# A change to a kernel

A Trainium2 kernel in Tile. Each change is traced through the code before it is run; then its result is given, and at the end why.

## The inputs

From the reference program:

~~~python
D_MODEL = 2048
BATCH = 1
SEQ = 512
DEPTH = 1
HEAD_DIM = 128
N_HEADS = D_MODEL // HEAD_DIM
N_HEADS_A = N_HEADS // 2
N_HEADS_B = N_HEADS - N_HEADS_A
WIDTH_A = N_HEADS_A * HEAD_DIM
WIDTH_B = N_HEADS_B * HEAD_DIM
DIL_CONFIGS = ((128, 1), (512, 4), (2048, 16))
DIL_BLOCK = 128
NSA_KV_GROUPS = 2
NSA_HPG = N_HEADS_B // NSA_KV_GROUPS
KV_WIDTH_B = NSA_KV_GROUPS * HEAD_DIM
CMP_BLOCK = 32
CMP_STRIDE = 16
CMP_HIDDEN = 2 * HEAD_DIM
SEL_BLOCK = 64
SEL_TOP_N = 16
SEL_FORCED_LOCAL = 2
SEL_Q_CHUNK = 64
FORCE_BONUS = 1.0e3
WIN_SIZE = 512
WIN_BLOCK = 128
N_GATES = 3
FFN_HIDDEN = -(-(8 * D_MODEL) // (3 * 256)) * 256
RMS_EPS = 1e-6
NEG_INF = -1e30
COL_SIZES = (WIDTH_A, WIDTH_A, WIDTH_A,
             WIDTH_B,
             KV_WIDTH_B, KV_WIDTH_B,
             KV_WIDTH_B, KV_WIDTH_B,
             KV_WIDTH_B, KV_WIDTH_B,
             N_HEADS_B * N_GATES)
P_IN = sum(COL_SIZES)
kernel_name = "hybrid_dilated_nsa_swiglu_block"
def setup_inputs(seed: int = 0) -> dict:
    key = jax.random.key(seed)
    ks = jax.random.split(key, 20)
    f32 = jnp.float32
    nrm = lambda k, shape, fan_in: jax.random.normal(k, shape, f32) * (fan_in ** -0.5)
    gain = lambda k, shape: 1.0 + 0.02 * jax.random.normal(k, shape, f32)
    return {
        "x": jax.random.normal(ks[0], (BATCH, SEQ, D_MODEL), f32),
        "norm1_g": gain(ks[1], (DEPTH, D_MODEL)),
        "w_in": nrm(ks[2], (DEPTH, D_MODEL, P_IN), D_MODEL),
        "cmp_pe_k": 0.1 * jax.random.normal(ks[3], (DEPTH, CMP_BLOCK, HEAD_DIM), f32),
        "cmp_w1_k": nrm(ks[4], (DEPTH, CMP_BLOCK * HEAD_DIM, CMP_HIDDEN), CMP_BLOCK * HEAD_DIM),
        "cmp_w2_k": nrm(ks[5], (DEPTH, CMP_HIDDEN, HEAD_DIM), CMP_HIDDEN),
        "cmp_pe_v": 0.1 * jax.random.normal(ks[6], (DEPTH, CMP_BLOCK, HEAD_DIM), f32),
        "cmp_w1_v": nrm(ks[7], (DEPTH, CMP_BLOCK * HEAD_DIM, CMP_HIDDEN), CMP_BLOCK * HEAD_DIM),
        "cmp_w2_v": nrm(ks[8], (DEPTH, CMP_HIDDEN, HEAD_DIM), CMP_HIDDEN),
        "grp_norm_a": gain(ks[9], (DEPTH, WIDTH_A)),
        "grp_norm_b": gain(ks[10], (DEPTH, WIDTH_B)),
        "w_out": nrm(ks[11], (DEPTH, WIDTH_A + WIDTH_B, D_MODEL), WIDTH_A + WIDTH_B),
        "norm2_g": gain(ks[12], (DEPTH, D_MODEL)),
        "w_gate": nrm(ks[13], (DEPTH, D_MODEL, FFN_HIDDEN), D_MODEL),
        "w_up": nrm(ks[14], (DEPTH, D_MODEL, FFN_HIDDEN), D_MODEL),
        "w_down": nrm(ks[15], (DEPTH, FFN_HIDDEN, D_MODEL), FFN_HIDDEN),
        "final_g": gain(ks[16], (D_MODEL,)),
    }
def setup_inputs(seed=0):
    import zlib
    import numpy as np
    out = dict(_drawn_inputs(seed))
    spreads = {}
    factors = {'norm1_g': 2.71,
     'cmp_pe_k': 8.0,
     'grp_norm_a': 15.389,
     'grp_norm_b': 15.802,
     'norm2_g': 5.2,
     'final_g': 8.433,
     'cmp_pe_v': 3.109}
    for name, (base, spread) in spreads.items():
        noise = np.random.default_rng([zlib.crc32(name.encode()), seed]).standard_normal(out[name].shape)
        drawn = base * np.exp(spread * noise) if base else spread * noise
        out[name] = __import__('jax').numpy.asarray(drawn.astype(out[name].dtype))
    for name, factor in factors.items():
        out[name] = (out[name] * factor).astype(out[name].dtype)
    return out
~~~

## The kernel

This version passes the check below. Parts that the changes do not touch are left out, as marked.

~~~python
import math
from collections import deque
from contextlib import ExitStack
import numpy as np
import concourse.bass as bass
import concourse.tile as tile
from concourse import mybir
from concourse._compat import with_exitstack
F32 = mybir.dt.float32
F32R = mybir.dt.float32r
AF = mybir.ActivationFunctionType
OP = mybir.AluOpType
S = 512
D = 2048
KB = D // 128
# ... lines 16 to 23 left out
OWN = tuple(range(3, FB - 1, 2))
MID = (0, 2)
END = (1, 3)
PASS2 = tuple(8 * b + a for a in range(8) for b in range(2))
# ... lines 28 to 38 left out
MH, ML, WH, WL = 32, 32, 16, 16
W1_AFTER = {"ks": (1, 2), "kw": (2, 3), "vs": (3, 2), "vw": (3, 0)}
SK = 6
NC = KB - 2 * SK
FIRST = {"C": 0, "P5": 4, "P1": 6, "P2": 8, "P6": 10, "P7": 12, "P3": 14, "P4": 16}
PLACES = {"P5": 0, "P1": 2, "P2": 4, "P6": 6, "C": 8, "P7": 12, "P3": 14, "P4": 16}
PAIR = 18
K_ORDER = [k for b in range(0, SK, 2) for k in (b, b + 1, SK + b, SK + b + 1)] + list(range(2 * SK, KB))
def plan():
    p = [("c", u) for u in range(8)]
    n = 0
    for name in ("ks", "kw", "vs", "vw"):
        for half in range(2):
            p.append(("in", name, 0, half))
            for _ in range(W1_AFTER[name][half]):
                p.append(("w1", n))
# ... lines 55 to 59 left out
    for half in (1, 0):
        p += [("out", nb, half) for nb in (range(KB) if half else PASS2)]
# ... lines 62 to 67 left out
def block_kernel(ctx: ExitStack, tc: tile.TileContext, xt, xn, xr, wst, wpr, wdn, smalls, wg, w2c, bias, ident_in, gfb, out):
# ... lines 69 to 72 left out
    base = ctx.enter_context(tc.tile_pool(name="base", bufs=1))
    wp = ctx.enter_context(tc.tile_pool(name="wp", bufs=1))
    ps = ctx.enter_context(tc.tile_pool(name="ps", bufs=1, space=bass.MemoryType.PSUM))
    scp = ctx.enter_context(tc.tile_pool(name="scp", bufs=1, space=bass.MemoryType.DRAM))
    def placed(pool, n, at, **kw):
        return pool.tile([128, n + 64], F32R, **kw)[:, at:at + n]
# ... lines 79 to 90 left out
    def plain(x):
        if x.shape[-1] == 256:
            return x.rearrange("p (j s) -> p j s", s=2)
        return x.rearrange("p (h j s) -> p h j s", h=2, s=2)
# ... lines 95 to 98 left out
    def both(x, n):
        return x.rearrange("p (s j) -> p j s", s=2)[:, :n // 2, :]
    def in_turn64(x):
        return x.rearrange("p (s j) -> p j s", s=2)
    def rows(x, m):
        return x.rearrange("p (n j s) -> p n j s", n=m, s=2)
    def row_pairs(x):
        return x.rearrange("p n (s j) -> p n j s", s=2)
# ... lines 107 to 115 stand in the diff
    for _ in range(9):
        pe.matmul(warm[:, :128], ones, ones, start=True, stop=True)
    raws = {}
    state = {"load": 0, "split": 0, "small": True}
    adding = {}
    done_heads = set()
    ob = scp.tile([128, KB * S], F32, name="ob")
    LA = 4
# ... lines 124 to 131 left out
    first_units = [k // 2 for k in K_ORDER[::2]] + list(range(KB // 2, pairs[0]))
    first_out = units.index(("out", 0, 1))
    loads = [(u, wst[u], None) for u in first_units]
    for i, u in enumerate(pairs):
        a11, a12, ca, a21, a22, cb = (wpr[i, :, 128 * a:128 * b] for a, b in (
            (0, SK), (SK, 2 * SK), (2 * SK, KB), (KB, KB + SK), (KB + SK, KB + 2 * SK), (KB + 2 * SK, 2 * KB)))
# ... lines 138 to 144 left out
    for u in range(first_out, n_units):
        if u == first_out + 1:
            loads.append((("ob", 14), 14, None))
        i = {10: 0, 11: 2, 12: 4, 13: 6}.get(u - first_out)
        if i is not None:
            loads.append((("ob", i), i, None))
        loads.append((u, wst[u - n_pairs], None))
# ... lines 152 to 167 left out
    def load_to(n):
        while state["load"] < min(n, len(loads)):
            key, src, more = loads[state["load"]]
            kind = key[0] if isinstance(key, tuple) else None
# ... lines 172 to 180 left out
            if tag == "rawh":
                half_of_[key] = halves.popleft()
                t = rest["ffn"].tile([128, 1024 + MH], F32, tag=half_of_[key], name="raw")[:, :1024]
# ... lines 184 to 193 left out
            elif kind == "ob":
                n_ = 1 if src in (6, 14) else 2
                sp.dma_start(t[:, :S * n_], ob[:, S * src:S * src + S * n_])
            elif isinstance(src, tuple):
# ... lines 198 to 212 left out
    def release(key):
        del raws[key]
        if tag_of[key] == "rawh":
            halves.append(half_of_.pop(key))
# ... lines 217 to 220 left out
    def wsplit(n, even):
# ... lines 222 to 224 left out
        at = MH if even else WH
        return ring[n][:, at:at + 1024], ring[n][:, at + 1024:at + 2048]
    class Job:
# ... lines 228 to 230 left out
        def first(self):
# ... lines 232 to 240 left out
            act.activation(self.h, self.src(), AF.Copy)
# ... lines 242 to 248 left out
    for i, u in enumerate(first_units):
        for k in range(2):
            jobs.append(Job(half_of(u, k), load=lambda i=i: load_to(i + 1), even=True, done=(u,) if k else ()))
# ... lines 252 to 265 left out
    def mm3(o, wh, wl, mh, ml, start, stop):
        pe.matmul(o, wh, mh, start=start, stop=False)
        pe.matmul(o, wh, ml, start=False, stop=False)
        pe.matmul(o, wl, mh, start=False, stop=stop)
    def mm3t(o, wh, wl, mh, ml, start, stop):
        mm3(plain(o), wh, wl, in_turn(mh), in_turn(ml), start, stop)
    def at(i, f):
        turns.setdefault(i, []).append(f)
    class Both(Job):
        def first(self):
            self.h, self.l = wsplit(self.n, self.even)
            for k in range(2):
                c = slice(512 * k, 512 * k + 128 * NC)
                act.activation(self.h[:, c], self.src()[:, c], AF.Copy, scale=(1.0, -1.0)[k])
# ... lines 280 to 289 left out
    class Part(Job):
        def first(self):
            self.h, self.l = (x[:, :128 * SK] for x in wsplit(self.n, self.even))
            act.activation(self.h, self.src(), AF.Copy)
# ... lines 294 to 307 left out
    for u in pairs:
        pair_at[u] = now_at
        js = {"P5": Part(raw_of(u, "Y")), "P1": Part(raw_of(u, "A11")), "P2": Part(raw_of(u, "A12")),
              "P6": Part(raw_of(u, "Y")), "C": Both(lambda u=u: raws[u, "C"], done=((u, "C"),)),
              "P7": Part(raw_of(u, "X"), done=((u, "X"),)), "P3": Part(raw_of(u, "Y"), done=((u, "Y"),)),
              "P4": Part(raw_of(u, "A22"), done=((u, "A22"),))}
        places = FIRST if u == pairs[0] else PLACES
        for name in places:
# ... lines 316 to 321 left out
            at(t - lead, j.first)
            at(t - lead + 1, j.second)
        at(now_at + (4 if u == pairs[0] else -1), plus(u, "A11"))
        at(now_at + (8 if u == pairs[0] else 6), plus(u, "A12"))
# ... lines 326 to 329 left out
    for i, j in enumerate(outs):
# ... lines 331 to 333 left out
        at(now_at - lead, j.first)
        at(now_at - (3 if i == 0 else min(lead, 2)), j.second)
# ... lines 336 to 373 left out
    class Rsqrt:
        def __init__(self, cols, width, eps=None, tag="misc", sums=None):
# ... lines 376 to 383 left out
            rs = base.tile([128, 8, 8], F32, tag="rs", name="rs", bufs=2)
# ... lines 385 to 398 left out
    class Spread:
        def __init__(self, col, on_act=False):
            self.n = col.shape[-1]
            self.r = base.tile([128, 512], F32, tag="r", name="r", bufs=2)
            for t in range(self.n):
                r = self.r[:, 128 * t:128 * t + 128]
                if on_act:
                    act.activation(r, ident, AF.Copy, scale=col[:, t:t + 1])
                else:
                    dve.tensor_scalar(r, ident, col[:, t:t + 1], None, op0=OP.mult)
        def __call__(self, copy=True, tag="misc", bufs=1, order=lambda o, i: (o, i)):
# ... lines 410 to 416 left out
            act.activation(o, i, AF.Copy)
            return self.r
    def to_plain(o, i):
        return plain(o), in_turn(i)
# ... lines 421 to 424 left out
    def split_act(i, src, gain):
        act.activation(ah[:, i, :], src, AF.Copy, scale=gain)
        dve.scalar_tensor_tensor(al[:, i, :], src, gain, ah[:, i, :].bitcast(F32), op0=OP.mult,
# ... lines 428 to 432 left out
    acc = ap_.tile([128, 2, S], F32, name="acc")
    cmp_ = ExitStack()
    cp = cmp_.enter_context(tc.tile_pool(name="cmp", bufs=1))
    xs = cp.tile([128, KB, S], F32, tag="kvs", name="xs")
    wgt = cp.tile([128, S], F32, tag="xa", name="wgt")[:, :KB * 24].rearrange("p (k c) -> p k c", k=KB)
    w2 = base.tile([128, S], F32, tag="r", name="w2", bufs=2).rearrange("p (a b) -> p a b", a=4)
# ... lines 439 to 444 left out
    for x, at_ in (("h", MH), ("l", ML)):
        t = placed(ap_, 3 * SK * 256, at_, name="t" + x).rearrange("p (n k c) -> p n k c", n=3, k=SK)
        for n, name in enumerate(("T2", "T3", "T4")):
            tn[name + x] = t[:, n]
    def tmp(name="tmp"):
        return ap_.tile([128, S], F32, tag="tmp", name=name, bufs=3)
    act.dma_start(sm, smalls)
    LO, HI = slice(0, 256), slice(256, 512)
    t1d = scp.tile([128, SK, 256], F32, name="t1d")
    td = {(x, n): scp.tile([128, 2, 256], F32, name=f"td{x}{n}") for x in ("T2", "T3", "T4") for n in range(2, SK, 2)}
# ... lines 455 to 462 left out
    act.activation(minus[:, :SK], sm[:, SM_G1 + SK:SM_G1 + 2 * SK], AF.Copy, scale=-1.0)
# ... lines 464 to 467 left out
    def row_load(tag, r, c):
        if tag == "r":
            t = base.tile([128, S], F32, tag="r", name="xrow", bufs=2)
        else:
            t = cp.tile([128, 2 * S if tag == "xb" else S], F32, tag=tag, name="xrow", bufs=1 if tag == "xb" else 2)
# ... lines 473 to 478 left out
    def terms_of(n):
        u, v = xs[:, n:n + 2, :], xs[:, SK + n:SK + n + 2, :]
        parts = ("T3", u[:, :, HI]), ("T2", v[:, :, HI]), ("T4", v[:, :, LO])
        def gain():
            for k in range(2):
                act.activation(u[:, k, :], u[:, k, :], AF.Copy, scale=sm[:, SM_G1 + n + k:SM_G1 + n + k + 1])
# ... lines 485 to 487 left out
        def high(k):
            act.activation(tn[parts[k][0] + "h"][:, n:n + 2, :], parts[k][1], AF.Copy)
        def low(k):
            h, l = (tn[parts[k][0] + x][:, n:n + 2, :] for x in "hl")
# ... lines 492 to 534 left out
        for tag, first_, then_, r, c in ROWS:
            if j == first_:
                row_load(tag, r, c)
        for tag, first_, then_, r, c in ROWS:
# ... lines 539 to 596 left out
    def t_load(n):
        t = cp.tile([128, 2 * S], F32, tag="xb", name="xb")
        back_in["T3"], back_in["T2"], back_in["T4"] = (x.rearrange("p (k c) -> p k c", k=2) for x in (
            t[:, :S], t[:, S:], cp.tile([128, S], F32, tag="xa", name="xa")))
# ... lines 601 to 651 left out
    def w1_unit(n):
# ... lines 653 to 657 left out
        for k in range(2):
            h, l = next_half()
            for a in range(2):
                q = 4 * i + 2 * k + a
                v, r = divmod(q, 16)
                wh, wl = h[:, 256 * a:256 * a + 256], l[:, 256 * a:256 * a + 256]
                pe.matmul(plain(p[:, :256]), kvs[:, s, v, r, :, :, :], in_turn(wh), start=(q == 0), stop=False,
                          skip_group_check=True)
                pe.matmul(plain(p[:64, :256]), kvs[:, s, v, r, 0, :, :], in_turn(wl), start=False, stop=(q == 31),
                          skip_group_check=True)
# ... lines 668 to 900 left out
    def step():
        if aux and aux[0][0]() and bank_in(t_use, T_GAP):
            t_use.append(hk[0])
# ... lines 904 to 932 left out
    def head_done(i, grp):
        def f(p):
            last = i % 8 == 7
            busy["o"] = hk[0] + 7
            if last:
                def put():
                    if "pairs" not in rest:
                        defer(1, put)
                    else:
                        i, gain = (7 if grp else 15), sm[:, (SM_GA, SM_GB)[grp] + 7:(SM_GA, SM_GB)[grp] + 8]
                        act.activation(lanes(ah[:, i, :]), turned(p), AF.Copy, scale=gain)
                        for c in (LO, HI):
                            dve.scalar_tensor_tensor(lanes(al[:, i, c]), turned(p[:, c]), gain, lanes(ah[:, i, c]).bitcast(F32),
# ... lines 946 to 948 left out
            else:
                out = []
                def copy():
                    out.append(base.tile([128, S], F32, tag="r", name="ost", bufs=2))
                    act.activation(lanes(out[0]), turned(p), AF.Copy)
                    act.dma_start(ob[:, S * i:S * i + S], out[0])
                    done_heads.add(i)
                defer(2, copy)
            def square():
# ... lines 958 to 962 left out
                t = out[0] if not last else base.tile([128, S], F32, tag="r", name="ost", bufs=2)
# ... lines 964 to 969 left out
    live = {}
# ... lines 971 to 978 left out
    def pmm(o, wh, wl, mh, ml, start, stop):
        o, mh, ml = plain(o), in_turn(mh), in_turn(ml)
        pe.matmul(o, wh, mh, start=start, stop=False, skip_group_check=True)
        pe.matmul(o, wh, ml, start=False, stop=False, skip_group_check=True)
        pe.matmul(o, wl, mh, start=False, stop=stop, skip_group_check=True)
    xterm = {"P1": tuple(a[:, 0:SK, LO] for a in (ah, al)), "P2": tuple(a[:, SK:2 * SK, LO] for a in (ah, al)),
             "P3": tuple(a[:, SK:2 * SK, HI] for a in (ah, al)), "P5": tuple(a[:, 0:SK, HI] for a in (ah, al))}
    for name, t in (("P4", "T4"), ("P6", "T2"), ("P7", "T3")):
        xterm[name] = tuple(tn[t + x] for x in "hl")
    def pair(u, names, finish_a, finish_b):
# ... lines 989 to 991 left out
        tl = {}
        def bank(key, tag):
            b[key] = ps.tile([128, 512], F32, tag=tag, name=key, bufs=1 if tag == "misc" else 2)
        def copy(key, o, p):
            def f():
                if key not in tl:
                    room()
                    tl[key] = tmp("t" + key)
                    live[u, key] = True
                act.activation(tl[key][:, o], p, AF.Copy)
            return f
        def add(key, o, p):
            return lambda: dve.tensor_tensor(tl[key][:, o], tl[key][:, o], p, op=OP.add)
        def prod(name, o, new):
            th, tl_ = xterm[name]
            for h in range(2):
                i = slot_()
                j = wide[pair_at[u] + places[name]]
                for k in range(SK // 2 * h, SK // 2 * h + SK // 2):
                    c = slice(128 * k, 128 * k + 128)
                    pmm(o, j.h[:, c], j.l[:, c], th[:, k, :], tl_[:, k, :], new and k == 0, k == SK - 1)
        every = slice(0, 512)
        places = FIRST if u == pairs[0] else PLACES
        def classical(a, new):
            j = wide[pair_at[u] + places["C"]]
            for n in range(4):
                slot_()
                for k in range(NC // 2 * (n % 2), NC // 2 * (n % 2) + NC // 2):
                    c = slice(512 * (n // 2) + 128 * k, 512 * (n // 2) + 128 * k + 128)
                    pmm(b[a if n < 2 else "G"], j.h[:, c], j.l[:, c], ah[:, 2 * SK + k, :], al[:, 2 * SK + k, :],
                        (n == 2 or new and n == 0) and k == 0, k == NC - 1)
        if places is FIRST:
            bank("H", "sc")
            bank("G", "misc")
            classical("H", True)
            later(0, copy("b", every, b["G"]))
        bank("F", "proj")
        prod("P5", b["F"][:, HI], True)
        later(0, (add if places is FIRST else copy)("b", HI, b["F"][:, HI]))
        bank("E", "proj")
        prod("P1", b["E"][:, LO], True)
        later(0, copy("a", LO, b["E"][:, LO]))
        prod("P2", b["F"][:, LO], False)
        prod("P6", b["E"][:, LO], False)
        later(0, copy("a", HI, b["E"][:, LO]))
        if places is FIRST:
            later(0, add("a", every, b["H"]))
        else:
            bank("G", "misc")
            classical("F", False)
            later(0, copy("b", LO, b["G"][:, LO]))
            later(0, add("b", HI, b["G"][:, HI]))
        prod("P7", b["E"][:, LO], False)
        later(0, add("b", HI, b["E"][:, LO]))
        prod("P3", b["F"][:, HI], False)
        later(0, add("a", every, b["F"]))
        later(0, lambda: finish_a(tl["a"], lambda: live.update({(u, "a"): False})))
        prod("P4", b["E"][:, LO], False)
        later(0, add("b", LO, b["E"][:, LO]))
        later(0, lambda: finish_b(tl["b"], lambda: live.update({(u, "b"): False})))
# ... lines 1052 to 1057 left out
    def finish(tag, scale, free_, then, keep=False):
        def f(t, gone):
            scaled(t, scale)
            def high():
                need(free_)
                x = two(tag, MH if tag[0] == "k" else WH)
                h, l, src = (apart(x[0]), apart(x[1]), pairs_of(t)) if tag[0] == "k" else x + (t,)
                act.activation(h, src, AF.Copy)
# ... lines 1066 to 1073 left out
    def finish_v(tag, scale, free_, v):
        def f(t, gone):
# ... lines 1076 to 1080 left out
            aux.append((lambda: hk[0] > start and free_(), run))
# ... lines 1082 to 1084 left out
    def kv_group(g, w1):
        nonlocal n1
        for name in ("ks", "kw", "vs", "vw"):
# ... lines 1088 to 1107 left out
            else:
# ... lines 1109 to 1114 left out
                aux.append((lambda: hk[0] > 3, run))
# ... lines 1116 to 1120 left out
    et_h = placed(late["pool"], 13 * 128, MH, name="et_h").rearrange("p (a b) -> p a b", b=128)
    et_l = placed(late["pool"], 13 * 128, ML, name="et_l").rearrange("p (a b) -> p a b", b=128)
# ... lines 1123 to 1134 left out
        if (which is bb, i) not in tables:
# ... lines 1136 to 1144 left out
        if (which is bb, i) not in tables:
# ... lines 1146 to 1150 left out
    def run_pair(u):
# ... lines 1152 to 1160 left out
        elif a == "qb":
            def got(q):
# ... lines 1163 to 1167 left out
                atts.append(c)
                atts.append(Att("sel", "sel", q, kv["ks"], kv["vs"], bb, 3 * j + 1, o, False, False))
                atts.append(Att("win", "win", q, kv["kw"], kv["vw"], bb, 3 * j + 2, o, False, True, head_done(8 + j, 1)))
# ... lines 1171 to 1173 left out
        else:
            v = V()
            def got(k):
                need(s_free("dil"))
                atts.append(Att("dil", "dil", rest["qa"], k, v, bias_of(ba, j), None, {}, True, True, head_done(j, 0)))
# ... lines 1179 to 1183 left out
    for n, u in enumerate(pairs):
        if n == n_pairs - 1:
            t0 = pair_at[u]
            for i in range(6):
                def back(i=i):
                    k = 8 + i - i % 2
                    split_act(i, raws["ob", k][:, S * (i % 2):S * (i % 2) + S], sm[:, SM_GB + i:SM_GB + i + 1])
                    if i % 2:
                        release(("ob", k))
                at(t0 + (5, 6, 10, 11, 19, 19)[i], back)
            def back6():
                split_act(6, raws["ob", 14][:, :S], sm[:, SM_GB + 6:SM_GB + 7])
                release(("ob", 14))
            at(n_out + 2, back6)
            for i in range(7):
                def back2(i=i):
                    k = i - i % 2
                    split_act(8 + i, raws["ob", k][:, S * (i % 2):S * (i % 2) + S], sm[:, SM_GA + i:SM_GA + i + 1])
                    if i % 2 or i == 6:
                        release(("ob", k))
                at(n_out + (20, 21, 23, 24, 26, 27, 29)[i], back2)
        run_pair(u)
    rest["pairs"] = True
    ORDER0 = ("P1", "P5", "P2", "P7", "P4", "P6", "P3")
    ORDER = ("P1", "P5", "P6", "P2", "P7", "P3", "P4")
    def quad_jobs(u, order, even, own):
# ... lines 1210 to 1217 left out
        r = {"P1": Job(raw("A11"), even=even), "P5": Job(raw("Y")), "P6": Job(raw("Y"), prep=comb("A11", last=not own)),
             "P2": Job(raw("A12")), "P7": Job(raw("X"), prep=comb("A11", "X") if own else None, done=((u, "X"),)),
             "P3": Job(raw("Y"), prep=comb("A12"), done=((u, "Y"),)), "P4": Job(raw("A22"), done=((u, "A22"),))}
        return [r[p] for p in order]
    def front(name, x):
        return term[name][x][:, :4, :].rearrange("p a b -> p (a b)")
    def kept(i):
        return lambda: tuple(front(("T2", "T3", "B22", "T4")[i], x) for x in range(2))
    sched = [("g", f, 0) for f in range(FB)] + [("mid", 0, 0)] + [("d", c, m) for c in range(NCH) for m in range(2)]
    now_at = n_wide
    for i, (kind, f, m) in enumerate(sched):
# ... lines 1229 to 1234 left out
        else:
            u = n_down + 8 * (2 * f + m)
            todo = [j for two_ in zip(*(quad_jobs(v, ORDER, True, v > u and f + 1 < NCH) for v in (u, u + 4))) for j in two_]
        for job in todo:
            job.n = rn
            rn += 1
            wide[now_at] = job
            at(now_at - 4, job.first)
            at(now_at - 3, job.second)
            if job.prep:
                at(now_at - (6 if kind == "d" else 5), job.prep)
# ... lines 1246 to 1251 left out
    for i, job in enumerate(final):
        at(now_at - 3 + i, job.first)
        at(now_at - 2 + i, job.second)
    def out_unit(half, tag="proj"):
        p = ps.tile([128, 512], F32, tag=tag, name="pab", bufs=1 if tag == "misc" else 2)
        c = 8 - 8 * half
        run_unit([(p, ah[:, c + k, :], al[:, c + k, :], k == 0, k == 7) for k in range(8)])
        return p
    class Two:
        def __init__(self, *parts):
            self.parts = [p.rearrange("p (a b) -> p a b", b=256) for p in parts]
        def __getitem__(self, i):
            _, n, c = i
            if isinstance(n, slice):
                assert (n.start or 0) // 4 == (n.stop - 1) // 4
                return self.parts[(n.start or 0) // 4][:, (n.start or 0) % 4:(n.stop - 1) % 4 + 1, c]
            return self.parts[n // 4][:, n % 4, c]
    def close_attention():
# ... lines 1270 to 1274 left out
            rest["a"], rest["q"] = (Spread(rest["r"].z[:, 4 * k:4 * k + 4]) for k in range(2))
        def both():
            rest["a"] = rest["a"](tag="o")
            side_hook[0] = close
        def close():
            side_hook[0] = lambda: None
            rest["q"] = rest["q"](tag="o")
            assert free["rawx"] == 1
# ... lines 1283 to 1293 stand in the diff
            for nb in range(KB):
                sp.dma_start(rest["hs"][:, nb, :], xn[nb])
            for nb, p in pab:
                later(max(nb - 1, 0), lambda nb=nb, p=p: add_b(nb, p))
        rest["closing"] = True
        side_hook[0] = lambda: None
        for n, f in zip(CLOSE, (norms, turn, both)):
            later(n, f)
    def last_steps():
        hook()
        if idle():
            close_attention()
    def add_b(nb, p):
        h = rest["hs"][:, nb, :]
        dve.tensor_tensor(h, h, rest["a"], op=OP.mult)
        dve.tensor_tensor(p, p, rest["q"], op=OP.mult)
# ... lines 1310 to 1315 stand in the diff
    parts = {}
    def piece(n, ks):
        part = n, ks[0] // 4
        if part not in parts:
            parts[part] = next_half()
        h, l = parts[part]
        for k in ks:
            c = slice(128 * (k % 4), 128 * (k % 4) + 128)
            mm3t(first[n], h[:, c], l[:, c], ah[:, k, :], al[:, k, :], k == 0, k == 7)
# ... lines 1325 to 1330 left out
    for x, y in ((0, ah), (1, ah), (0, al)):
        for n in range(3):
            pe.matmul(plain(first[n]), parts[n, 1][x][:, 384:512], in_turn(y[:, 7, :]), start=False, stop=y is al)
    side_hook[0]()
    pab.extend(enumerate(first))
    for nb in range(3, KB):
# ... lines 1337 to 1339 left out
            if nb == 5 and "closing" not in rest:
                need(idle)
                close_attention()
        p = out_unit(1, TAGS[nb])
        if "hs" in rest:
            later(0, lambda nb=nb, p=p: add_b(nb, p))
        else:
            pab.append((nb, p))
# ... lines 1348 to 1353 stand in the diff
    def gain2(nb):
        return sm[:, SM_G2 + nb:SM_G2 + nb + 1]
    def high(name, n, src, gain=1.0):
        act.activation(lanes(term[name][0][:, n, :]), turned(src), AF.Copy, scale=gain)
    def low(name, n, src, gain=None):
        h, l = (lanes(a[:, n, :]) for a in term[name])
        src = turned(src)
        if gain is None:
# ... lines 1362 to 1364 left out
    def terms(nb):
        h, k, n = hs[:, nb, :], hs[:, nb % 8, :], nb % 8
        g, gk = gain2(nb), gain2(nb % 8)
        sq = ps.tile([128, S], F32, tag="sc", name="sq", bufs=2)
        t = ps.tile([128, S], F32, tag="t", name="tm", bufs=2)
# ... lines 1370 to 1376 left out
        if nb < 8:
            def s1():
                dve.tensor_tensor(t[:, LO], h[:, LO], h[:, HI], op=OP.subtract)
                squares()
                high("B11", n, h[:, LO], g)
                high("T1", n, t[:, LO], g)
            def s2():
                sums()
                low("B11", n, h[:, LO], g)
                low("T1", n, t[:, LO], g)
            return [s1, s2]
        def s1():
            squares()
            act.activation(t[:, LO], k[:, HI], AF.Copy, scale=gk)
            high("B21", n, h[:, LO], g)
        def s2():
            dve.scalar_tensor_tensor(t[:, LO], h[:, HI], g, t[:, LO], op0=OP.mult, op1=OP.subtract)
            sums()
            low("B21", n, h[:, LO], g)
# ... lines 1396 to 1400 left out
        def s4():
            dve.scalar_tensor_tensor(t[:, LO], h[:, LO], g, t[:, HI], op0=OP.mult, op1=OP.subtract)
            low("T2", n, t[:, HI], -1.0)
            high("T4", n, t[:, LO], -1.0)
        def s5():
            low("T4", n, t[:, LO], -1.0)
        return [s1, s2, s3, s4, s5]
    for i in range(KB):
# ... lines 1409 to 1416 left out
    OPERAND = {"P1": "B11", "P2": "B21", "P3": "B22", "P4": "T4", "P5": "T1", "P6": "T2", "P7": "T3"}
    BANK = {"P1": "E", "P6": "E", "P7": "E", "P4": "E", "P5": "F", "P3": "F", "P2": "G"}
    TAG = {"E": "proj", "F": "sc", "G": "t"}
    BANK0 = {"P1": ("a", "proj"), "P2": ("a", "proj"), "P7": ("P7", "proj"), "P5": ("P5", "o"), "P4": ("P4", "sc"),
             "P6": ("P6", "sc"), "P3": ("P3", "t")}
    st = {}
    def mm(o, wh, wl, mh, ml, start, stop):
        o, mh, ml = plain(o), in_turn(mh), in_turn(ml)
# ... lines 1425 to 1430 stand in the diff
        else:
            key = BANK[name]
            tag = TAG[key]
            if f == 1:
                tag = {"E": "t", "G": "proj"}.get(key, tag)
        new = name in ("P1", "P5", "P2") or (key == name)
        if new and not (name == "P2" and key == "a"):
            st[key] = ps.tile([128, 512], F32, tag=tag, name=key, bufs=1 if tag == "o" else 2)
        else:
            new = False
        p = st[key]
        th, tl = term[OPERAND[name]]
        for k in range(2):
            i = tick()
            job = wide[i - k]
# ... lines 1446 to 1452 stand in the diff
        return 4 if name in ONCE else 4 * ((c + 1) % 2)
    def mmw(o, xh, xl, wh, wl, start, stop):
        o, wh, wl = plain(o), in_turn(wh), in_turn(wl)
        pe.matmul(o, xh, wh, start=start, stop=False, skip_group_check=True)
        pe.matmul(o, xh, wl, start=False, stop=False, skip_group_check=True)
        pe.matmul(o, xl, wh, start=False, stop=stop, skip_group_check=True)
    def down_product(c, name):
        key = BANK[name]
        new = name in ("P1", "P5", "P2")
        if new:
            st[key] = [ps.tile([128, 512], F32, tag=t, name=key + str(i), bufs=1 if t in ("misc", "o") else 2)
                       for i, t in enumerate(DTAG[key])]
        th, tl = term[OPERAND[name]]
        n0 = place(c, OPERAND[name])
        for k in range(4):
            i = tick()
            job = wide[i - k % 2]
            w = slice(512 * (k % 2), 512 * (k % 2) + 512)
            for t in range(2):
                x = slice(128 * t, 128 * t + 128)
                mmw(st[key][t], th[:, n0 + k, x], tl[:, n0 + k, x], job.h[:, w], job.l[:, w], new and k == 0, k == 3)
    def add(o, a, b):
        dve.tensor_tensor(o, a, b, op=OP.add)
    def sub(o, a, b):
        dve.tensor_tensor(o, a, b, op=OP.subtract)
    stage = [a[:, 12:16, :].rearrange("p a b -> p (a b)") for a in (ah, al)]
    scr = [scp.tile([128, 14 * 1024], F32, name=f"scr{c}") for c in range(NCH)]
    def st_high(k, n, src):
        act.activation(stage[0][:, 256 * k:256 * k + 256 * n], src, AF.Copy)
# ... lines 1482 to 1490 left out
    NAMES = ("B11", "T1", "B21", "B22", "T2", "T3", "T4")
    def fetch(c, name, x, queue=sp):
        k = 7 * x + NAMES.index(name)
        n = place(c, name)
        queue.dma_start(term[name][x][:, n:n + 4, :].bitcast(F32), scr[c][:, 1024 * k:1024 * k + 1024].rearrange("p (a b) -> p a b", b=256))
    def pair_terms(f, u):
        def even1():
            st["v"] = ps.tile([128, 512], F32, tag="o", name="v")
            act.activation(st["v"][:, HI], u[:, HI], AF.Copy)
# ... lines 1500 to 1502 left out
        def even3():
            act.activation(st["v"][:, LO], u[:, HI], AF.Copy)
# ... lines 1505 to 1522 left out
            later(8, lambda: store(f // 2))
    def hidden(f, u):
        h, l = ah[:, 12 + f % PH, :], al[:, 12 + f % PH, :]
        n = 4 if f == FC else 0
        later(n, lambda: act.activation(h, u, AF.Copy, scale=-1.0))
        later(n + 1, lambda: dve.scalar_tensor_tensor(l, u, -1.0, h.bitcast(F32), op0=OP.mult, op1=OP.subtract))
    def gate(f, name):
# ... lines 1530 to 1535 stand in the diff
        def g5():
            st["u"] = ft()
            act.activation(st["u"][:, HI], x("F"), AF.Copy)
# ... lines 1539 to 1555 stand in the diff
            later(0, {"P2": g2, "P7": g7, "P3": g3, "P4": g4}[name])
        if name == "P4":
            later(0, lambda: after_gate(f))
    def after_gate(f):
        (pair_terms if f < FC else hidden)(f, st["u"])
    def gate0(name):
        p = dict(st)
        def x(k):
            return p[k][:, :256]
        def g1():
            st["g"] = ft()
            act.activation(st["g"][:, LO], x("a"), AF.Copy)
        def g6():
# ... lines 1569 to 1571 left out
            add(u[:, LO], g[:, HI], x("P7"))
# ... lines 1573 to 1575 left out
            def rest():
                add(u[:, LO], u[:, LO], x("P4"))
# ... lines 1578 to 1580 left out
        def g3():
            g, u = st["g0"], st["u"]
            add(g[:, HI], g[:, HI], x("P3"))
# ... lines 1584 to 1586 left out
        if name in ("P1", "P6", "P3"):
            later({"P1": 0, "P6": 1, "P3": 2}[name], {"P1": g1, "P6": g6, "P3": g3}[name])
# ... lines 1589 to 1592 left out
    def down(m, name):
        p = st[BANK[name]]
        g, at_, op = {"P1": (m, 0, sub), "P5": (2 + m, 2, add), "P6": (m, 2, sub), "P2": (m, 0, sub),
                      "P7": (2 + m, 2, add), "P3": (m, 2, sub), "P4": (2 + m, 0, add)}[name]
# ... lines 1597 to 1601 left out
    def turn_in(nb):
# ... lines 1603 to 1606 left out
        def back(t):
            c = slice(128 * t, 128 * t + 128)
            act.activation(hs[:, nb, c], p[:, c], AF.Copy, scale=z[:, t:t + 1])
        for t in range(4):
            later(1 + t, lambda t=t: back(t))
    def hid_mm(p, t, k, wh, wl):
        x = slice(128 * t, 128 * t + 128)
        mmw(p, ah[:, 12 + k, x], al[:, 12 + k, x], wh, wl, k == 0, k == PH - 1)
    def middle():
        tags = iter(("misc", "o", "t", "sc", "proj", "t", "sc", "proj"))
        for g in MID:
            p = []
            for t in range(4):
                tag = next(tags)
                p.append(ps.tile([128, 512], F32, tag=tag, name="pm", bufs=1 if tag in ("misc", "o") else 2))
            for k in range(PH):
                for t in range(4):
                    if t % 2 == 0:
                        i = tick()
                        if t == 0 and k % 2 == 0:
                            job = wide[i]
# ... lines 1628 to 1631 left out
                    hid_mm(p[t], t, k, job.h[:, w], job.l[:, w])
# ... lines 1633 to 1635 left out
    def square(g, t, x=None):
        if "rs" not in fin:
            fin["rs"] = base.tile([128, 8, 8], F32, tag="rs", name="rs", bufs=2)
# ... lines 1639 to 1643 left out
    def gained(g, t):
        dve.tensor_tensor(piece_of(g, t), piece_of(g, t), blocks(gf(g)), op=OP.mult)
# ... lines 1646 to 1650 left out
    def gf(g):
        return gfs[g // 2][:, 512 * (g % 2):512 * (g % 2) + 512]
    gfs = []
    for kind, f, m in sched:
        if kind == "mid":
            middle()
            continue
        order = ORDER if kind == "d" or f else ORDER0
        for i, name in enumerate(order):
            if kind == "d":
# ... lines 1661 to 1667 stand in the diff
                    twice = [(OPERAND[n], x) for n in ORDER for x in range(2) if OPERAND[n] not in ONCE]
                    once = [(n, x) for n in ONCE for x in range(2)]
                    due = once[i:i + 1] if m else twice[i:i + (1 if i < 6 else 2)]
                    for n, x in due:
                        later(1, lambda c=f + 1, n=n, x=x: fetch(c, n, x))
                elif m:
                    for j in (i,) if i < 6 else (6, 7):
                        later(1, lambda j=j: square(MID[j // 4], j % 4))
# ... lines 1676 to 1681 left out
            if f:
                gate(f, name)
                if f <= KB and name == "P2":
                    turn_in(f - 1)
                if f == FB - 1:
                    for x in range(2):
                        later(6 + 2 * i + 2 * x, lambda name=name, x=x: fetch(0, OPERAND[name], x, act))
                    if i == 2:
                        halves.extend(n + x for n in ONCE[:2] for x in "hl")
                        free["rawh"] = len(halves)
            else:
                if name == "P7":
# ... lines 1694 to 1701 left out
    def last():
# ... lines 1703 to 1714 left out
        def scaled(t, groups):
            y = rs[:, 6, t:t + 1]
            for g in groups:
# ... lines 1718 to 1722 left out
                if g in mixed:
                    act.activation(blocks(o[:, c]), piece_of(g, t), AF.Copy, scale=y)
                else:
                    dve.scalar_tensor_tensor(blocks(o[:, c]), piece_of(g, t), y, blocks(gf(g)), op0=OP.mult, op1=OP.mult)
# ... lines 1727 to 1733 left out
        for n in range(8):
            t, i = divmod(n, 2)
            g = END[i]
            if n < 7:
                p = ps.tile([128, 512], F32, tag=tags[n % 3], name="pl", bufs=2)
                for k in range(PH):
                    if k % 2 == 0:
                        tick()
                    job = final[2 * i + k // 2]
                    w = slice(512 * (k % 2), 512 * (k % 2) + 512)
                    hid_mm(p, t, k, job.h[:, w], job.l[:, w])
# ... lines 1745 to 1749 left out
            else:
                part(t)
                for x in range(2):
                    p = ps.tile([128, 512], F32, tag=tags[(n + x) % 3], name="pl", bufs=2)
                    for k in range(PH):
                        job = final[2 * i + k // 2]
                        w = slice(512 * (k % 2) + 256 * x, 512 * (k % 2) + 256 * x + 256)
                        hid_mm(p[:, :256], t, k, job.h[:, w], job.l[:, w])
# ... lines 1758 to 1786 left out
    mult = ((r <= 128).astype(np.float64) + (r % 4 == 0) + (r % 16 == 0)) * (r >= 0)
# ... lines 1788 to 1797 left out
def _layout(a):
# ... lines 1799 to 1830 left out
    for i, u in enumerate(pairs):
        for k in range(2):
            for half in range(2):
                at = 2048 * k + 1024 * half
                wpr[i, :, at:at + 1024] = cols(w_in, IN_OFF[u[1 + k]] + 128 * u[3], half).reshape(128, 1024)
# ... lines 1836 to 1848 left out
_OUT = (4, 128, D)
def kernel(**inputs):
# ... lines 1851 to 1856 left out
    for name, a in laid.items():
        arrays[f"in_{name}_dram"] = a
        args.append(nc.dram_tensor(f"in_{name}_dram", a.shape, mybir.dt.from_np(a.dtype),
                                   kind="ExternalInput").ap())
    args.append(nc.dram_tensor("out_0_dram", _OUT, F32, kind="ExternalOutput").ap())
# ... lines 1862 to 1865 left out
    return np.ascontiguousarray(y.reshape(1, S, D))
~~~

## The check

Each version is built for the chip and then run in the instruction-level simulator with its race detector on. The run must end, and the outputs must be finite and agree with the reference within bounds. A version can fail by a data race, a semaphore race, a deadlock, NaN or inf, wrong values, a read of memory that it has not written, or a refusal by the build. The simulator fills memory that was never written with NaN and refuses most reads of bytes that still belong to an earlier tile. Tile gives a tile its slot at its first write; tiles of one tag take their slots in the order in which the code first writes them, while other ready work may be reordered; a deadlock over slots is found when the kernel is built.

## Change 1, to the kernel above

~~~diff
--- before.py
+++ after.py
@@ -107,9 +107,9 @@
     sm = base.tile([128, NSM], F32, name="sm")
     ident = base.tile([128, 128], F32, name="ident")
     ones = base.tile([128, 128], F32, name="ones")
-    slot = {x: base.tile([128, KB * S + 64], F32R, name="a" + x) for x in "hl"}
-    ah = slot["h"][:, MH:MH + KB * S].rearrange("p (a b) -> p a b", b=S)
-    al = slot["l"][:, ML:ML + KB * S].rearrange("p (a b) -> p a b", b=S)
+    slot = base.tile([128, 2 * (KB * S + 64)], F32R, name="a").rearrange("p (x c) -> p x c", x=2)
+    ahl = slot[:, :, MH:MH + KB * S].rearrange("p x (a b) -> p x a b", b=S)
+    ah, al = ahl[:, 0], ahl[:, 1]
     dve.memset(ones, 1.0)
     act.activation(ident[:, :1], ones[:, :1], AF.Sqrt)
     warm = ps.tile([128, 512], F32, tag="misc", name="warm")
@@ -1283,11 +1283,17 @@
             attn.close()
             state["small"] = False
             ffn = rest["ffn"] = ctx.enter_context(tc.tile_pool(name="ffn", bufs=1))
-            for name in ("B11", "T1", "B21"):
+            for name in ("B11", "T1"):
                 term[name] = tuple(Two(ffn.tile([128, MH + 1024], F32R, tag=name + x, name=name + x)[:, MH:],
                                        ffn.tile([128, 1024 + MH], F32R, name=name + x + "2")[:, :1024]) for x in "hl")
-            term["T4"] = tuple(placed(ffn, 2048, at, name="T4" + x).rearrange("p (a b) -> p a b", b=256)
-                               for x, at in (("h", MH), ("l", ML)))
+            t4 = ffn.tile([128, 2 * (2048 + 64)], F32R, name="T4").rearrange("p (x c) -> p x c", x=2)[:, :, MH:MH + 2048]
+            term["T4"] = tuple(t4[:, x].rearrange("p (a b) -> p a b", b=256) for x in range(2))
+            joint["T4"] = lambda n: t4[:, :, 256 * n:256 * n + 256]
+            b21 = [ffn.tile([128, 2 * (1024 + MH)], F32R, tag="B21" + x, name="B21").rearrange("p (x c) -> p x c", x=2)
+                   for x in "ab"]
+            b21 = [b[:, :, o:o + 1024] for b, o in zip(b21, (MH, 0))]
+            term["B21"] = tuple(Two(*(b[:, x] for b in b21)) for x in range(2))
+            joint["B21"] = lambda n: b21[n // 4][:, :, 256 * (n % 4):256 * (n % 4) + 256]
             rest["hs"] = ffn.tile([128, KB, S], F32, name="hs")
             pools["rawx"] = ffn
             free["rawx"] = 2
@@ -1310,6 +1316,7 @@
         dve.tensor_tensor(h, h, p, op=OP.add)
     side_hook[0] = last_steps
     term = {}
+    joint = {}
     pab = []
     TAGS = ("misc", "proj", "proj", "sc", "sc", "t", "t") + ("proj", "proj", "sc", "sc", "t", "t", "proj", "proj", "sc")
     first = [ps.tile([128, 512], F32, tag=t, name="pab", bufs=1 if t == "misc" else 2) for t in TAGS[:3]]
@@ -1348,6 +1355,7 @@
     rab, hs, ffn = rest["r"], rest["hs"], rest["ffn"]
     for i, name in enumerate(("T3", "T2", "B22")):
         term[name] = tuple(a[:, 4 * i:4 * i + 4, :].rearrange("p a (b c) -> p (a b) c", c=256) for a in (ah, al))
+        joint[name] = lambda n, i=i: ahl[:, :, 4 * i + n // 2, 256 * (n % 2):256 * (n % 2) + 256]
     def ft(name="ft"):
         return ffn.tile([128, S], F32, tag="ft", name=name, bufs=2)
     sacc = ft("sacc")
@@ -1425,6 +1433,11 @@
         pe.matmul(o, wh, mh, start=start, stop=False, skip_group_check=True)
         pe.matmul(o, wh, ml, start=False, stop=False, skip_group_check=True)
         pe.matmul(o, wl, mh, start=False, stop=stop, skip_group_check=True)
+    JOINT = ("P2", "P7", "P3", "P4")
+    def mm_joint(p, wh, wl, m, start, stop):
+        m = m.rearrange("p x (s j) -> p x j s", s=2)
+        pe.matmul(p.rearrange("p (x j s) -> p x j s", x=2, s=2), wh, m, start=start, stop=False, skip_group_check=True)
+        pe.matmul(plain(p[:, :256]), wl, m[:, 0], start=False, stop=stop, skip_group_check=True)
     def product(f, name):
         if not f:
             key, tag = BANK0[name]
@@ -1446,7 +1459,11 @@
             for s in range(4):
                 c = slice(512 * k + 128 * s, 512 * k + 128 * s + 128)
                 n = 4 * k + s
-                mm(p[:, :256], job.h[:, c], job.l[:, c], th[:, n, :], tl[:, n, :], new and k == 0 and s == 0, k == 1 and s == 3)
+                first_, last_ = new and k == 0 and s == 0, k == 1 and s == 3
+                if f and name in JOINT:
+                    mm_joint(p, job.h[:, c], job.l[:, c], joint[OPERAND[name]](n), first_, last_)
+                else:
+                    mm(p[:, :256], job.h[:, c], job.l[:, c], th[:, n, :], tl[:, n, :], first_, last_)
     DTAG = {"E": ("proj", "sc"), "F": ("t", "t"), "G": ("misc", "o")}
     ONCE = ("B11", "T1", "B21")
     def place(c, name):
@@ -1530,6 +1547,9 @@
         p = {k: st[k] for k in "EFG" if k in st}
         def x(k):
             return p[k][:, :256]
+        def add_both(o, k):
+            add(o, o, x(k))
+            add(o, o, p[k][:, 256:])
         def g1():
             st["g"] = ft() if f > 1 else base.tile([128, S], F32, tag="r", name="r", bufs=2)
             act.activation(st["g"][:, LO], x("E"), AF.Copy)
@@ -1539,17 +1559,20 @@
         def g6():
             act.activation(st["g"][:, HI], x("E"), AF.Copy)
         def g2():
-            add(st["g"][:, LO], st["g"][:, LO], x("G"))
+            add_both(st["g"][:, LO], "G")
         def g7():
-            add(st["u"][:, HI], st["u"][:, HI], x("E"))
+            add_both(st["u"][:, HI], "E")
         def g3():
             g = st["g"]
-            add(g[:, HI], g[:, HI], x("F"))
+            add_both(g[:, HI], "F")
             dve.tensor_tensor(g, g, st["r2"], op=OP.mult)
             act.activation(g, g, AF.Silu)
             later(0, lambda: dve.tensor_tensor(st["u"][:, HI], st["u"][:, HI], g[:, HI], op=OP.mult))
         def g4():
-            dve.tensor_tensor(st["u"][:, LO], x("E"), st["g"][:, LO], op=OP.mult)
+            u = st["u"][:, LO]
+            act.activation(u, p["E"][:, 256:], AF.Copy)
+            add(u, u, x("E"))
+            dve.tensor_tensor(u, u, st["g"][:, LO], op=OP.mult)
         if name in ("P1", "P5", "P6"):
             soon.setdefault(pos["half"] + (3 if name == "P5" else 0), []).append({"P1": g1, "P5": g5, "P6": g6}[name])
         else:
@@ -1661,7 +1684,9 @@
                 down_product(f, name)
                 if f == 2 and not m and not i:
                     for x in range(2):
-                        gfs.append(ffn.tile([128, MH + 1024], F32, tag="B21" + "hl"[x], name="gf")[:, :1024])
+                        if not x:
+                            gfs.extend(ffn.tile([128, 2 * (MH + 1024)], F32, tag="B21a", name="gf")
+                                       .rearrange("p (x c) -> p x c", x=2)[:, k, :1024] for k in range(2))
                         act.dma_start(gfs[x], gfb[:, 1024 * x:1024 * x + 1024])
                 down(m, name)
                 if f + 1 < NCH:
~~~

### Trace

1. The diff, hunk by hunk.
 - Base pool: the two tiles "ah" and "al" become one tile "a" of 2 × 8256 columns, viewed as `ahl`. `ah` and `al` are its two planes.
 - ffn pool: T4h and T4l become one tile of 2 × 2112. The four B21 tiles become two, tags B21a and B21b, each 2 × 1056. `joint` gains views.
 - `joint = {}` is added beside `term`; T3, T2 and B22 get joint views over `ahl`.
 - `mm_joint`: a 512-column matmul plus a 256-column one, used for P2, P7, P3 and P4 when `f` is nonzero.
 - `gate`: `add_both`, and a new `g4`, also read PSUM columns 256:512.
 - `gfs`: the two tiles of tags B21h and B21l are replaced by an `extend` over tag B21a.

2. Base tile. MH and ML are both 32, so plane x spans 8256x+32 to 8256x+8224, the old placement inside each half. Bytes: 2 × 8256 × 4 = 66048, the same as two tiles of 33024. `rearrange(..., b=S)` gives 16 blocks of 512. Writers through `ah` and `al` reach the same elements that `ahl` names.

3. Joint views of T3, T2 and B22. The term view maps n to block 4i + n//2, columns 256·(n%2). For i=1: n=0 gives block 4, columns 0:256; n=3 gives block 5, 256:512; n=7 gives block 7, 256:512. The lambda gives the same numbers, with `i=i` bound at definition. Bytes written through `term[name][0]` and `[1]` are therefore those read as m[:, 0] and m[:, 1].

4. T4 and B21 views. T4 plane x is [2112x+32, 2112x+2080), eight blocks of 256. B21: n=0..3 lie in tile a at offset 32, n=4..7 in tile b at offset 0. At n=5 the joint view is `b21[1][:, :, 256:512]`, and `Two` yields parts[1] block 1, which agrees. Do the halves appended to `halves` name a vanished tag? `ONCE[:2]` is B11 and T1, whose tags keep their h and l suffixes, so B21 is not among them.

5. Operands of `mm_joint`. The moving view is [128, 2, 128, 2]: one partition dim and three element dims, 512 elements in all, the limit the Trainium skill's TensorE page gives. The plane step is 8256, 2112 or 1056 elements, all inside a 16-bit step. The output is 512 fp32 of one bank. Plane 0 puts wh·mh in 0:256 and plane 1 puts wh·ml in 256:512; the second matmul adds wl·mh to 0:256. The sum of the halves is the old three-term product.

6. Is the upper half valid when P7 first touches E? P1 starts E with `mm` on p[:, :256]. The Trainium skill's PSUM page says that a first matmul clears bits over the whole 2 KiB bank, so columns 256:512 have clear bits. P6 writes only 0:256. P7 at n=0 overwrites 256:512, n=1..7 accumulate, and P4 adds onto that. For F, P5 clears and P3 overwrites its upper half; G is started by P2 over all 512 columns. No stale value enters.

7. Consumers. `g2` adds both halves of G; `g7` adds E lower (P1+P6+P7) and upper (P7's share); `g3` does the same for F. `g4` copies E's upper half (the P7 and P4 shares), adds E lower, then multiplies by the gate. Each DVE add has one PSUM input. ACT writes `u`, the LO half of `st["u"]`, before DVE adds to it, and Tile orders the two through that tile. `g1`, `g5` and `g6` run before the upper parts matter to them, since P1, P5 and P6 still use `mm`. With f=0 the old path and `gate0` remain.

8. The gf tiles. The code is `gfs.extend(ffn.tile([128, 2 * (MH + 1024)], F32, tag="B21a", name="gf").rearrange(...)[:, k, :1024] for k in range(2))`. How many tiles does it make? The element of a generator expression is evaluated for each k, and `ffn.tile` stands inside the element. At k=0 a tile T0 is made and gfs[0] is its plane 0; at k=1 a second tile T1 is made and gfs[1] is its plane 1. Both have tag B21a, and the pool has bufs=1, so there is one slot.

9. First occupant of that slot: B21 blocks 0..3. In the down phase `place` returns 4 for ONCE names, so only tile b is refilled and tile a is free after the last gate product. The x=0 DMA, the first write of T0, can then take the slot.

10. Second occupant. The x=1 DMA is the first write of T1 and must wait for T0's release, which follows every read of T0. `gf(g)` reads gfs[g//2], so g=0 and g=1 read T0, while g=2 and g=3 read T1. `gained(0, t)` belongs to MID and comes early. Group 1 belongs to END: `scaled` reads `gf(1)` for the unmixed groups in `last()`, for t up to 3. T0 thus lives to the final token block.

11. Do T1's readers have to run before that point? `gained(2, 3)` and the unmixed groups 2 and 3 of `scaled` read T1. In `last()`, n=0..7 alternates g=1 and g=3 for each t, so block 0's output needs gf(3) while T0 still awaits block 3's gf(1). Could the scheduler do all four blocks of group 1 first? The slots of `o` and the order within `scaled` are in lines left out. If `o` has fewer than four slots, block 3 waits for block 0's store, which waits for gf(3) in T1, which waits for T0's release, which waits for block 3: a cycle.

12. Could T1 instead be read before it is written? Tile makes the readers depend on the DMA, so the form is a wait and not a stale read. The old code had distinct tags B21h and B21l, one slot each, and therefore no such wait.

13. Weighing. The joint matmuls, clear bits, views and evacuation close. The remaining fault is T0 and T1 sharing one slot while their reads interleave through the last block. The expected result is a slot cycle found when the kernel is built. The reservation is that the output tile's slot count is unseen, so reordering could conceivably let it through.

Verdict before the run: it deadlocks (chance of passing: 17 in 100).

### Result

The version deadlocked.

~~~text
DeadlockException: Deadlock detected!
Tile gf_18820 (needed by I-18822, InstDMACopy from kernel.py::1690) is waiting for a slot of tag 'B21a' of pool 'ffn' (bufs=1); all of that tag's slots are held by gf_18819.
Tile raw_18897 (needed by I-18898, InstDMACopy from kernel.py::206) is waiting for a slot of tag 'rawx' of pool 'ffn' (bufs=2); all of that tag's slots are held by raw_18653, raw_18722.
If the tiles on a line above must be live at the same time, raise bufs= for their tag or give some of them another tag.
  line 1887, in kernel: with tile.TileContext(nc) as tc:
~~~

## Trying a fix

Steps 8 and 10 found it: the generator calls `ffn.tile` once per k, so gf_18820 waits in the x=1 DMA for the single 'B21a' slot that gf_18819 keeps. The raw_18897 line likely follows from that stall. A repair can make one tile and slice both planes from it.

~~~diff
--- before.py
+++ after.py
@@ -1686,6 +1686,6 @@
                     for x in range(2):
                         if not x:
-                            gfs.extend(ffn.tile([128, 2 * (MH + 1024)], F32, tag="B21a", name="gf")
-                                       .rearrange("p (x c) -> p x c", x=2)[:, k, :1024] for k in range(2))
+                            gft = ffn.tile([128, 2 * (MH + 1024)], F32, tag="B21a", name="gf").rearrange("p (x c) -> p x c", x=2)
+                            gfs.extend(gft[:, k, :1024] for k in range(2))
                         act.dma_start(gfs[x], gfb[:, 1024 * x:1024 * x + 1024])
                 down(m, name)
~~~

One tile of 2112 columns now takes the 'B21a' slot, and both DMAs write disjoint planes of it, so neither waits for the other's readers. The B21 blocks 0 to 3 have had their last gate read by then, and the space total is unchanged. The remaining risk is that the 'rawx' wait has a cause of its own, or that the joint products, whose values no run has yet shown, hide a fault; their arithmetic and cleared bits hold on recounting. Chance of passing: 85 in 100.

The patched version passed the check.

The pass confirms that one tile for both gf planes removes the stall. The 'rawx' wait went with it although the patch touches no 'rawx' tile, so that wait had no sufficient cause of its own; the edges that tie it to the gf tiles stand in lines left out. The patch cures the fault and gives up neither an overlap nor a part of the change. No run tested the other hunks alone, so none is proven by itself, and the patched version was not run on a chip.

## Why change 1 failed

The message gives the rule: tiles that must be live together need more `bufs` or separate tags. The code gives the count: a tile is made each time its `tile()` call is evaluated, and the message names two gf tiles, gf_18819 and gf_18820. Before the change each gf half had a tag of its own, with one slot each, so one half's DMA did not depend on the other half's readers.

On a chip. The build stops while the instructions are being ordered, so no program exists and nothing reaches a chip.

The trace in hindsight. The forecast before the first run was right. Steps 8 to 11 decided it: two tiles of one tag, one slot, reads interleaved through `last()`. Step 11 reached its cycle through the slots of the output tile `o`, which stand in lines left out; the message names no such tile, but a 'rawx' wait with bufs=2 beside the 'B21a' one. So the shared slot was found, while the edge that closes the cycle was a conditional guess. Step 9 has tile a free after the last gate product, and the message fits: the first gf tile did get the slot. Step 13's reservation about reordering is settled, for the build stopped on a deadlock. The patched version keeps the joint matmuls, views and `add_both` and passes, which fits steps 2 to 7.

To carry over. When separate tiles are merged under one tag, count how many times the `tile()` call is evaluated, including inside a generator expression, and compare the number of tiles live together with the tag's `bufs`.
